# A change to a kernel

A Trainium2 kernel in Tile. Each change is traced through the code before it is run; then its result is given, and at the end why.

## The inputs

From the reference program:

~~~python
D_MODEL = 1024
BATCH = 1
SEQ = 1024
DEPTH = 1
MEM_LEN = 256
MIX_W = 512
N_BRANCH = 3
CONV_K = 3
SB_HEADS = 8
SB_HEAD_DIM = MIX_W // SB_HEADS
SB_BLOCK = 128
RWKV_HEADS = 8
RWKV_HEAD = MIX_W // RWKV_HEADS
DECAY_LORA = 64
ICLR_LORA = 64
GATE_LORA = 128
VRES_LORA = 32
DECAY_SCALE = math.exp(-0.5)
CA_HEADS = 4
CA_HEAD_DIM = D_MODEL // CA_HEADS
FFN_DIM = 2816
FFN_CONV_K = 3
RMS_EPS = 1e-6
GN_EPS = 64e-5
CONV_COLS = 3 * MIX_W
SB_COLS = 3 * MIX_W
GATE_COLS = N_BRANCH * D_MODEL
RWKV_COLS = 3 * MIX_W + DECAY_LORA + ICLR_LORA + GATE_LORA
COMB_COLS = CONV_COLS + SB_COLS + GATE_COLS + RWKV_COLS
OFF_SB = CONV_COLS
OFF_GATE = OFF_SB + SB_COLS
OFF_RWKV = OFF_GATE + GATE_COLS
kernel_name = "hybrid_gated_conv_stickbreak_rwkv7_block"
_drawn_inputs = setup_inputs
def setup_inputs(seed: int = 0) -> dict:
    key = jax.random.key(seed)
    ks = iter(jax.random.split(key, 48))
    def nrm(shape, scale):
        return jax.random.normal(next(ks), shape, jnp.float32) * scale
    def gain(shape):
        return 1.0 + nrm(shape, 0.02)
    L, Lv, D, W, F = DEPTH, DEPTH - 1, D_MODEL, MIX_W, FFN_DIM
    return {
        "x": nrm((BATCH, SEQ, D), 1.0),
        "mem": nrm((BATCH, MEM_LEN, D), 1.0),
        "norm_mix": gain((L, D)),
        "w_comb": nrm((L, D, COMB_COLS), D ** -0.5),
        "conv_w": nrm((L, CONV_K, W), 0.5),
        "mu_rwkv": jax.random.uniform(next(ks), (L, RWKV_COLS), jnp.float32),
        "w0": 0.5 + nrm((L, W), 0.5),
        "w_lora": nrm((L, DECAY_LORA, W), 0.1),
        "a0": nrm((L, W), 0.3),
        "a_lora": nrm((L, ICLR_LORA, W), 0.1),
        "g_lora": nrm((L, GATE_LORA, W), GATE_LORA ** -0.5),
        "k_k": 1.0 + nrm((L, W), 0.1),
        "k_a": 1.0 + nrm((L, W), 0.1),
        "r_k": nrm((L, RWKV_HEADS, RWKV_HEAD), 0.1),
        "lnx_w": gain((L, W)),
        "lnx_b": nrm((L, W), 0.02),
        "w_vres": nrm((Lv, D, VRES_LORA), D ** -0.5),
        "mu_vres": jax.random.uniform(next(ks), (Lv, VRES_LORA), jnp.float32),
        "v0": nrm((Lv, W), 0.3),
        "v_lora": nrm((Lv, VRES_LORA, W), 0.1),
        "branch_proj": nrm((L, N_BRANCH, W, D), W ** -0.5),
        "gate_b": nrm((L, N_BRANCH, D), 0.01),
        "w_mix_out": nrm((L, D, D), D ** -0.5),
        "norm_ca": gain((L, D)),
        "norm_mem": gain((L, D)),
        "ca_wq": nrm((L, D, D), D ** -0.5),
        "ca_wkv": nrm((L, D, 2 * D), D ** -0.5),
        "ca_wo": nrm((L, D, D), D ** -0.5),
        "norm_ffn": gain((L, D)),
        "ffn_up": nrm((L, D, 2 * F), D ** -0.5),
        "ffn_conv_w": nrm((L, FFN_CONV_K, 2 * F), 0.5),
        "ffn_conv_b": nrm((L, 2 * F), 0.02),
        "ffn_down": nrm((L, F, D), F ** -0.5),
        "norm_final": gain((D,)),
    }
def setup_inputs(seed=0):
    import zlib
    import numpy as np
    out = dict(_drawn_inputs(seed))
    spreads = {}
    factors = {'norm_mix': 2.794,
     'k_k': 8.0,
     'lnx_w': 8.0,
     'lnx_b': 8.0,
     'gate_b': 8.0,
     'norm_ca': 8.0,
     'norm_mem': 8.0,
     'norm_ffn': 5.396,
     'ffn_conv_b': 5.024,
     'norm_final': 2.842}
    for name, (base, spread) in spreads.items():
        noise = np.random.default_rng([zlib.crc32(name.encode()), seed]).standard_normal(out[name].shape)
        drawn = base * np.exp(spread * noise) if base else spread * noise
        out[name] = jnp.asarray(drawn.astype(out[name].dtype))
    for name, factor in factors.items():
        out[name] = (out[name] * factor).astype(out[name].dtype)
    return out
~~~

## The kernel

This version passes the check below. Parts that the changes do not touch are left out, as marked.

~~~python
import math
from contextlib import ExitStack
import concourse.bass as bass
import concourse.tile as tile
from concourse import mybir
from concourse.masks import make_identity
F32 = mybir.dt.float32
F32R = mybir.dt.float32r
AF = mybir.ActivationFunctionType
ALU = mybir.AluOpType
PSUM = bass.MemoryType.PSUM
DRAM = bass.MemoryType.DRAM
P = 128
D = 1024
T = 1024
KD = D // P
W = 512
MEM = 256
FF = 2816
NF = FF // P
NT = T // P
DS = math.exp(-0.5)
RMS_EPS = 1e-6
GN_EPS = 64e-5
OFF_SB = 3 * W
OFF_GATE = 6 * W
OFF_RWKV = OFF_GATE + 3 * D
SEG = 256
NSEG = T // SEG
CH = 64
CPS = SEG // CH
RIGHT = "right"
FILL_R = 22
FILL_S = 2
def hybrid_block(tc, A, out, dbg=None, stop=None):
    nc = tc.nc
    v_, s_, g_, pe = nc.vector, nc.scalar, nc.gpsimd, nc.tensor
    dma = nc.sync.dma_start
    root = ExitStack()
    def pool(stack, name, bufs=1, space=None):
        kw = dict(name=name, bufs=bufs)
        if space is not None:
            kw["space"] = space
        if space is not DRAM:
            kw["reuse_waits"] = "tile"
        return stack.enter_context(tc.tile_pool(**kw))
    def f32(ap):
        return ap.bitcast(F32)
    with root:
        const = pool(root, "const")
        pd = pool(root, "pd", 2, PSUM)
        pq = pool(root, "pq", 4, PSUM)
        dram = pool(root, "dram", 1, DRAM)
        def PD():
            return pd.tile([P, 1024], F32, name="pd")
        def PQ():
            return pq.tile([P, 512], F32, name="pq")
        gate_d = dram.tile([3, KD, P, T], F32, name="gate_d")
        y_d = dram.tile([3, P, 4, T], F32, name="y_d")
        AR_d = dram.tile([NSEG, P, 4, CPS, 2, CH], F32, name="AR_d")
        BK_d = dram.tile([NSEG, P, 4, CPS, 2, CH], F32, name="BK_d")
        v_d = dram.tile([P, 4, T], F32, name="v_d")
        bon_d = dram.tile([P, 4, T], F32, name="bon_d")
        g_d = dram.tile([P, 4, T], F32, name="g_d")
        ident = const.tile([P, P], F32, name="ident")
        make_identity(nc, ident)
        blk2 = const.tile([P, 2], F32, name="blk2")
        v_.memset(blk2, 0.0)
        v_.memset(blk2[0:64, 0:1], 1.0)
        v_.memset(blk2[64:128, 1:2], 1.0)
        bm = const.tile([P, P], F32, name="bm")
# ... lines 72 to 74 left out
        cmat = const.tile([P, P], F32, name="cmat")
        v_.scalar_tensor_tensor(cmat, bm, -1.0 / 64, ident, ALU.mult, ALU.add)
        gm = const.tile([P, P], F32, name="gm")
        g_.memset(gm, 1.0)
# ... lines 79 to 85 left out
        PC = const.tile([P, 4, 16], F32, name="PC")
        prm = const.tile([P, 78], F32, name="prm")
        prf = const.tile([P, 176], F32, name="prf")
        omm = const.tile([P, 14], F32, name="omm")
# ... lines 90 to 92 left out
        OF = {n: o for n, o, _ in prm_src}
        def flat(ap):
            n = len(ap.shape)
            names = " ".join("abcd"[:n])
            return ap.rearrange(f"{names} -> ({names})") if n > 1 else ap
        def params():
            with tc.tile_pool(name="prow", bufs=1, reuse_waits="tile") as pr:
                rows = pr.tile([78, P], F32, name="rows")
                for n, o, r in prm_src:
                    dma(rows[o:o + r, :], flat(A[n]).rearrange("(r p) -> r p", p=P))
                ps = PQ()
                pe.transpose(out=ps[:, 0:78], in_=rows, identity=ident[0:78, 0:78])
                s_.copy(prm, ps[:, 0:78])
                v_.tensor_scalar(omm, prm[:, 0:14], -1.0, 1.0, ALU.mult, ALU.add)
                cw = A["ffn_conv_w"][0]
                for half in range(2):
                    rf = pr.tile([88, P], F32, name=f"rf{half}")
                    if half == 0:
                        dma(rf, cw[0:2].rearrange("k (r p) -> (k r) p", p=P))
                    else:
                        dma(rf[0:44, :], cw[2].rearrange("(r p) -> r p", p=P))
                        dma(rf[44:88, :], A["ffn_conv_b"][0].rearrange("(r p) -> r p", p=P))
                    ps = PQ()
                    pe.transpose(out=ps[:, 0:88], in_=rf, identity=ident[0:88, 0:88])
                    s_.copy(prf[:, half * 88:half * 88 + 88], ps[:, 0:88])
        def col(name, j):
            return prm[:, OF[name] + j:OF[name] + j + 1]
        def bcast_row(pl, ap, name):
            t = pl.tile([P, D], F32, name=name)
            dma(t, ap.to_broadcast([P, D]))
            return t
        def rsqrt(pl, v, n):
            r = pl.tile([P, n], F32, name="rs", bufs=4)
            t = pl.tile([P, n], F32, name="rt", bufs=4)
            s_.activation(t, v, AF.Sqrt)
            v_.reciprocal(r, t)
            v_.tensor_tensor(t, r, r, ALU.mult)
            v_.tensor_tensor(t, t, v, ALU.mult)
            v_.tensor_scalar(t, t, -0.5, 1.5, ALU.mult, ALU.add)
            v_.tensor_tensor(r, r, t, ALU.mult)
            return r
        def rms_scale(pl, xt, gb, o):
            junk = pl.tile([P, D], F32, name="junk")
            ss = pl.tile([P, 1], F32, name="ss", bufs=4)
            s_.activation(junk, xt, AF.Square, accum_out=ss)
            xg = pl.tile([P, D], F32, name="xg", bufs=2)
            g_.tensor_tensor(xg, xt, gb, ALU.mult)
            v_.tensor_scalar(ss, ss, 1.0 / D, RMS_EPS, ALU.mult, ALU.add)
            rs = rsqrt(pl, ss, 1)
            v_.tensor_scalar(o, xg, rs, None, ALU.mult)
        def norm_T(pl, xt, gb, hi, lo, c0):
            xs = pl.tile([P, D], F32, name="xs", bufs=2)
            rms_scale(pl, xt, gb, xs)
            for b in range(2):
                ps = PQ()
                for j in range(4):
                    pe.transpose(out=ps[:, j * P:(j + 1) * P],
                                 in_=xs[:, (4 * b + j) * P:(4 * b + j + 1) * P], identity=ident)
                p3 = ps.rearrange("p (j t) -> p j t", j=4)
                h = hi[:, 4 * b:4 * b + 4, c0:c0 + P]
                s_.copy(h, p3)
                v_.tensor_tensor(lo[:, 4 * b:4 * b + 4, c0:c0 + P], p3, f32(h), ALU.subtract)
        def split_tile(pl, src, shape, lo_e="dve", tag="w", parts=2, rbufs=3):
            lo = pl.tile(shape, F32R, name=tag + "l")
            hi = pl.tile(shape, F32R, name=tag + "h")
            n = shape[1] // parts
            for q in range(parts):
                sl = slice(q * n, (q + 1) * n)
                raw = pl.tile([P, n] + list(shape[2:]), F32, name=tag + "r", bufs=rbufs)
                with tc.high_priority(offset=400):
                    dma(raw, src[:, sl])
                with tc.high_priority(offset=100):
                    s_.copy(hi[:, sl], raw)
                    (v_ if lo_e == "dve" else g_).tensor_tensor(lo[:, sl], raw, f32(hi[:, sl]),
                                                                ALU.subtract)
            return hi, lo
        def dense_fm(ps, wh, wl, xh, xl, nk, kw, half_outer=False):
            def three(k, h):
                o = ps[:, h * 512:(h + 1) * 512]
                pe.matmul(o, wh(k), xh(k, h), start=k == 0, stop=False)
                pe.matmul(o, wh(k), xl(k, h), start=False, stop=False)
                pe.matmul(o, wl(k), xh(k, h), start=False, stop=k == nk - 1)
# ... lines 175 to 189 left out
        xn_hi = xnp.tile([P, KD, T], F32R, name="xn_hi")
        xn_lo = xnp.tile([P, KD, T], F32R, name="xn_lo")
        w_comb = A["w_comb"][0].rearrange("(k p) c -> p k c", p=P)
        def proj(pl, c0, half_outer=False, **kw):
            wh, wl = split_tile(pl, w_comb[:, :, c0:c0 + P], [P, KD, P], **kw)
            ps = PD()
            dense_fm(ps, lambda k: wh[:, k, :], lambda k: wl[:, k, :],
                     lambda k, h: xn_hi[:, k, h * 512:(h + 1) * 512],
                     lambda k, h: xn_lo[:, k, h * 512:(h + 1) * 512], KD, None, half_outer)
            return ps
        wf = pool(mix, "wf", 2)
        params()
        with tc.tile_pool(name="start", bufs=1, reuse_waits="tile") as sp:
            gb = bcast_row(sp, A["norm_mix"][0:1, :], "gb")
            for i in range(NT):
                xt = sp.tile([P, D], F32, name="xt", bufs=8)
                dma(xt, A["x"][0, i * P:(i + 1) * P, :])
                norm_T(sp, xt, gb, xn_hi, xn_lo, i * P)
        def head_stats(src, st, c, tts):
            for tt in tts:
                pe.matmul(st[:, c(tt):c(tt) + 2], src(tt), blk2, start=True, stop=True)
        def bcast_T(pl, vals, tag):
            bc = pl.tile([P, 16, 64], F32, name=tag)
            s_.copy(bc, vals[:, 0:16][:, :, None].to_broadcast([P, 16, 64]))
            return bc
        with ExitStack() as st:
            wp = wf
            kp = pool(st, "kp", 1)
            lw = kp.tile([P, W], F32, name="lw")
            dma(lw[0:64, :], A["w_lora"][0])
            dma(lw[64:128, :], A["a_lora"][0])
            gw = kp.tile([P, W], F32, name="gw")
            dma(gw, A["g_lora"][0])
            rm = kp.tile([P, T], F32, name="rm")
            v_.memset(rm, 1.0)
            v_.memset(rm[:, ::CH], 0.0)
            def shifted(c, idx, tag, bufs=1, half_outer=False):
                ps = proj(wp, OFF_RWKV + c * P, half_outer)
                t = kp.tile([P, T], F32, name=tag, bufs=bufs)
                s_.activation(t, ps, AF.Identity, scale=omm[:, idx:idx + 1])
                v_.scalar_tensor_tensor(t[:, 1:T], ps[:, 0:T - 1], prm[:, idx:idx + 1],
                                        t[:, 1:T], ALU.mult, ALU.add)
                return t
# ... lines 233 to 236 left out
            def lora(w, x):
                ps = PD()
                for h in range(2):
                    pe.matmul(ps[:, h * 512:(h + 1) * 512], w, x[:, h * 512:(h + 1) * 512],
                              start=True, stop=True)
                return ps
            for p in range(4):
                cs_ = slice(p * P, (p + 1) * P)
                sg = kp.tile([P, T], F32, name="sg")
                s_.activation(sg, lora(lw[0:64, cs_], xl[0:64, :]), AF.Sigmoid,
                              bias=col("w0", p))
                a = kp.tile([P, T], F32, name="a", bufs=2)
                s_.activation(a, lora(lw[64:128, cs_], xl[64:128, :]), AF.Sigmoid,
                              bias=col("a0", p))
                gt = kp.tile([P, T], F32, name="gt")
                s_.copy(gt, lora(gw[:, cs_], xg))
                dma(g_d[:, p, :], gt)
                cs = kp.tile([P, T], F32, name="cs")
# ... lines 255 to 257 left out
                Pt = kp.tile([P, T], F32, name="Pt")
# ... lines 259 to 261 left out
                AR = kp.tile([P, 16, 2, CH], F32, name="AR")
                BK = kp.tile([P, 16, 2, CH], F32, name="BK")
                def c3(t):
                    return t.rearrange("p (c t) -> p c t", t=CH)
                k = shifted(4 + p, 4 + p, "k")
                kkr = kp.tile([P, T], F32, name="kkr")
                s_.activation(kkr, k, AF.Identity, scale=col("k_k", p))
                sq = kp.tile([P, T], F32, name="sq", bufs=2)
# ... lines 270 to 272 left out
                nv = kp.tile([P, 16], F32, name="nv", bufs=2)
                v_.tensor_copy(nv, stt[:, 0:16])
                nr = kp.tile([P, 16], F32, name="nr", bufs=2)
                s_.activation(nr, nv, AF.Sqrt)
                v_.tensor_scalar(nr, nr, 1e-30, None, ALU.max)
                ni = kp.tile([P, 16], F32, name="ni", bufs=2)
# ... lines 279 to 305 left out
                rk = kp.tile([P, T], F32, name="sq", bufs=2)
# ... lines 307 to 312 left out
                bon = kp.tile([P, T], F32, name="bon")
# ... lines 314 to 323 left out
        ftp = pool(mix, "ft", 2)
        def conv_tile(j):
            ps = proj(wf, W + j * P, lo_e="pool")
            u = ftp.tile([P, T], F32, name="ft")
            s_.copy(u, ps)
            ps = proj(wf, 2 * W + j * P, lo_e="pool")
            v_.tensor_tensor(u, ps, u, ALU.mult)
            t = ftp.tile([P, T], F32, name="ft")
            s_.activation(t, u, AF.Identity, scale=col("conv_w", 8 + j))
            v_.scalar_tensor_tensor(t[:, 1:T], u[:, 0:T - 1], col("conv_w", 4 + j), t[:, 1:T],
                                    ALU.mult, ALU.add)
            v_.scalar_tensor_tensor(t[:, 2:T], u[:, 0:T - 2], col("conv_w", j), t[:, 2:T],
                                    ALU.mult, ALU.add)
            ps = proj(wf, j * P, lo_e="pool")
            v_.tensor_tensor(t, ps, t, ALU.mult)
            dma(y_d[0][:, j, :], t)
        def gate_tile(n, j):
            ps = proj(wf, OFF_GATE + n * D + j * P, lo_e="pool")
            t = ftp.tile([P, T], F32, name="ft")
            s_.activation(t, ps, AF.Sigmoid, bias=col("gate_b", n * KD + j))
            dma(gate_d[n, j], t)
        fillers = [(lambda n=n, j=j: gate_tile(n, j)) for n in range(3) for j in range(KD)]
        fillers = fillers[:18] + [(lambda j=j: conv_tile(j)) for j in range(4)] + fillers[18:]
        def fill(n):
            for _ in range(min(n, len(fillers))):
                fillers.pop(0)()
        with ExitStack() as st:
            rp = pool(st, "rp", 1)
            S = rp.tile([P, 4, P], F32, name="S", bufs=2)
            v_.memset(S, 0.0)
            for s in range(NSEG):
                t0 = s * SEG
                AR = rp.tile([P, 4, CPS, 2, CH], F32, name="ARs")
                dma(AR.rearrange("p a c x t -> p (a c x t)"),
                    AR_d[s].rearrange("p a c x t -> p (a c x t)"))
                BK = rp.tile([P, 4, CPS, 2, CH], F32, name="BKs")
                dma(BK.rearrange("p a c x t -> p (a c x t)"),
                    BK_d[s].rearrange("p a c x t -> p (a c x t)"))
                v3 = rp.tile([P, 4, SEG + CH], F32, name="v3")
# ... lines 363 to 367 left out
                G = rp.tile([P, CPS, 8, P], F32, name="G")
# ... lines 369 to 380 left out
                n_d = dram.tile([2, 32, 32, 32], F32, name=f"n_d{s}")
                y3_d = dram.tile([3, 32, 32, 32], F32, name=f"y3_d{s}")
# ... lines 383 to 386 left out
                N = rp.tile([64, 32, 32], F32, name="slv", bufs=3)
                dma(N.rearrange("s i t -> s (i t)"), n_d.rearrange("b s i t -> (b s) (i t)"))
                Y = rp.tile([64, 32, 32], F32, name="slv", bufs=3)
                g_.memset(Y, 0.0)
                g_.memset(Y.rearrange("s i t -> s (i t)")[:, ::33], 1.0)
                for j in range(31, 0, -1):
                    n = 32 - j
                    tm = rp.tile([64, 256], F32, name="tm", bufs=2)
# ... lines 395 to 398 left out
                YT = rp.tile([32, 32, 32], F32, name="slv", bufs=3)
# ... lines 400 to 402 left out
                Y11T = rp.tile([32, 32, 32], F32, name="slv", bufs=3)
                dma(Y11T, y3_d[2].rearrange("s i t -> i s t"))
                Y22 = rp.tile([32, 32, 32], F32, name="slv", bufs=3)
# ... lines 406 to 410 left out
                Am = rp.tile([32, 32, 32], F32, name="slv", bufs=3)
# ... lines 412 to 427 left out
                ys = rp.tile([P, 4, SEG], F32, name="ys")
                for c in range(CPS):
                    BKT = rp.tile([P, 4, P], F32, name="BKT", bufs=2)
# ... lines 431 to 435 left out
                    UV = rp.tile([P, 8, 64], F32, name="UV", bufs=2)
# ... lines 437 to 441 left out
                    PCm = rp.tile([P, 4, P], F32, name="PCm")
# ... lines 443 to 452 left out
                    X = rp.tile([64, 8, 64], F32, name="X", bufs=2)
# ... lines 454 to 464 left out
                    S2 = rp.tile([P, 4, P], F32, name="S", bufs=2)
# ... lines 466 to 477 left out
                    S = S2
                cen = rp.tile([P, 4, SEG], F32, name="cen")
                sq = rp.tile([P, 4, SEG], F32, name="sqb")
# ... lines 481 to 492 left out
                nv = rp.tile([P, 16], F32, name="nv", bufs=2)
# ... lines 494 to 496 left out
                bon = rp.tile([P, 4, SEG], F32, name="bon")
                dma(bon, bon_d[:, :, t0:t0 + SEG])
                gt = rp.tile([P, 4, SEG], F32, name="gt")
                dma(gt, g_d[:, :, t0:t0 + SEG])
                for hf in range(2):
                    ps = PQ()
                    for q in range(2):
                        pr = 2 * hf + q
                        for tt in range(2):
                            pe.transpose(
                                out=ps[:, q * SEG + tt * P:q * SEG + (tt + 1) * P],
                                in_=bc[:, tt * 8 + 2 * pr:tt * 8 + 2 * pr + 2, :]
                                .rearrange("p a b -> p (a b)"), identity=ident)
                    c2 = cen[:, 2 * hf:2 * hf + 2, :].rearrange("p a t -> p (a t)")
                    v_.tensor_tensor(c2, ps, c2, ALU.mult)
                for pr in range(4):
                    g_.tensor_scalar(cen[:, pr, :], cen[:, pr, :], col("lnx_w", pr),
                                     col("lnx_b", pr), ALU.mult, ALU.add)
                g_.tensor_tensor(cen, cen, bon, ALU.add)
                v_.tensor_tensor(cen, cen, gt, ALU.mult)
                dma(y_d[2][:, :, t0:t0 + SEG], cen)
        fill(FILL_R)
        with ExitStack() as st:
            wp = wf
            sp = pool(st, "sb", 1)
            def sb_proj(p):
                ps = proj(wp, OFF_SB + 1024 + p * P)
                vf = sp.tile([P, T], F32, name="vf")
                s_.copy(vf, ps)
                vt = sp.tile([P, 8, 2, 2, 64], F32R, name=f"vt{p % 2}")
                for b in range(2):
                    ps = PQ()
                    for j in range(4):
                        pe.transpose(out=ps[:, j * P:(j + 1) * P],
# ... lines 531 to 538 left out
                for h in range(2):
                    a0, b0 = 64 * h, 64 - 64 * h
                    t = sp.tile([P, T], F32R, name=f"ks{p % 2}", bufs=2)
# ... lines 542 to 546 left out
                for h in range(2):
                    a0, b0 = 64 * h, 64 - 64 * h
                    t = sp.tile([P, T], F32R, name=f"qh{p % 2}", bufs=2)
                    u = sp.tile([P, T], F32R, name=f"ql{p % 2}", bufs=2)
# ... lines 551 to 557 left out
            def sb_att(p, vt, ks, qh, ql):
                yo = sp.tile([P, T], F32, name="yo")
                for h in range(2):
                    for m in range(4):
                        Zs = []
                        for i in (2 * m, 2 * m + 1):
# ... lines 564 to 570 left out
                            Z = sp.tile([P, T], F32, name="Z", bufs=3)
                            B = sp.tile([P, T], F32, name="B", bufs=2)
# ... lines 573 to 594 left out
                        for jj in range(m + 1):
# ... lines 596 to 601 left out
                            ah = sp.tile([P, 512], F32R, name="ah", bufs=3)
                            al = sp.tile([P, 512], F32R, name="al", bufs=3)
# ... lines 604 to 613 left out
                        tp = sp.tile([P, 256], F32, name="tp", bufs=2)
# ... lines 615 to 619 left out
            for p in range(4):
                sb_att(p, *cur)
                if p < 3:
                    cur = sb_proj(p + 1)
                fill(FILL_S)
        fill(len(fillers))
        mix.close()
        if dbg is not None:
            for nm, t in (("y", y_d), ("gate", gate_d)):
                if nm in dbg:
                    dma(dbg[nm], t)
        if stop == "mix":
            return
        hp = root.enter_context(tc.tile_pool(name="h", bufs=1, reuse_waits="tile", side=RIGHT))
        h = [hp.tile([P, D], F32, name=f"h{i}") for i in range(NT)]
        def accumulate(wp, acts, wrows, after=None):
            ws = [split_tile(wp, r, [P, D]) for r in wrows]
            n = len(acts)
            for i in range(NT):
                ps = PD()
                tk = slice(i * P, (i + 1) * P)
                for k in range(n):
                    (ah, al), (wh, wl) = acts[k], ws[k]
                    for c in range(2):
                        cs = slice(c * 512, (c + 1) * 512)
                        pe.matmul(ps[:, cs], ah[:, tk], wh[:, cs], start=k == 0, stop=False)
                        pe.matmul(ps[:, cs], ah[:, tk], wl[:, cs], start=False, stop=False)
                    for c in range(2):
                        cs = slice(c * 512, (c + 1) * 512)
                        pe.matmul(ps[:, cs], al[:, tk], wh[:, cs], start=False, stop=k == n - 1)
                v_.tensor_tensor(h[i], ps, h[i], ALU.add)
                if after is not None:
                    after(i)
        with ExitStack() as st:
            wp = pool(st, "wm", 4)
            mp = pool(st, "mg", 1)
            accp = pool(st, "mac", 1)
            acc = [accp.tile([P, T], F32, name=f"acc{j}") for j in range(KD)]
            ap = pool(st, "ma", 4)
            acts = []
            for ni, n in enumerate((0, 2, 1)):
                yh = mp.tile([P, 4, T], F32R, name="yh")
                yl = mp.tile([P, 4, T], F32R, name="yl")
                for k in range(4):
                    yr = mp.tile([P, T], F32, name="gt", bufs=3)
                    dma(yr, y_d[n][:, k, :])
                    s_.copy(yh[:, k, :], yr)
                    v_.tensor_tensor(yl[:, k, :], yr, f32(yh[:, k, :]), ALU.subtract)
                bp = A["branch_proj"][0, n].rearrange("(k p) c -> p k c", p=P)
                for j in range(KD):
                    if j % 2 == 0:
                        wh, wl = split_tile(wp, bp[:, :, j * P:(j + 2) * P], [P, 4, 2 * P])
                    gt = mp.tile([P, T], F32, name="gt", bufs=3)
                    dma(gt, gate_d[n, j])
                    ps = PD()
                    c0 = (j % 2) * P
                    dense_fm(ps, lambda k: wh[:, k, c0:c0 + P], lambda k: wl[:, k, c0:c0 + P],
                             lambda k, f: yh[:, k, f * 512:(f + 1) * 512],
                             lambda k, f: yl[:, k, f * 512:(f + 1) * 512], 4, None)
                    if ni == 0:
                        v_.tensor_tensor(acc[j], ps, gt, ALU.mult)
                    elif ni == 1:
                        v_.tensor_tensor(gt, ps, gt, ALU.mult)
                        g_.tensor_tensor(acc[j], acc[j], gt, ALU.add)
                    else:
                        v_.tensor_tensor(gt, ps, gt, ALU.mult)
                        v_.tensor_tensor(gt, acc[j], gt, ALU.add)
                        mh = ap.tile([P, T], F32R, name="mh")
                        ml = ap.tile([P, T], F32R, name="ml")
                        s_.copy(mh, gt)
                        v_.tensor_tensor(ml, gt, f32(mh), ALU.subtract)
                        acts.append((mh, ml))
                        if j == 3:
                            for i in range(NT):
                                dma(h[i], A["x"][0, i * P:(i + 1) * P, :])
                        if j % 4 == 3:
                            accumulate(wp, acts[j - 3:j + 1],
                                       [A["w_mix_out"][0, k * P:(k + 1) * P, :]
                                        for k in range(j - 3, j + 1)])
        def dbg_h(nm):
            if dbg is not None and nm in dbg:
                for i in range(NT):
                    dma(dbg[nm][i * P:(i + 1) * P, :], h[i])
        dbg_h("h1")
        if stop == "h1":
            return
        with ExitStack() as st:
            wp = pool(st, "wc", 3)
            cp = pool(st, "ca", 1)
            mk = cp.tile([P, 8, MEM], F32R, name="mk_hi")
            mkl = cp.tile([P, 8, MEM], F32R, name="mk_lo")
            mv = cp.tile([P, 2, D], F32R, name="mv_hi")
            mvl = cp.tile([P, 2, D], F32R, name="mv_lo")
            with ExitStack() as s2:
                mp = pool(s2, "memn", 1)
                mT = mp.tile([P, KD, MEM], F32R, name="mT_hi")
                mTl = mp.tile([P, KD, MEM], F32R, name="mT_lo")
                gb = bcast_row(mp, A["norm_mem"][0:1, :], "gb")
                for i in range(2):
                    mt = mp.tile([P, D], F32, name="mt", bufs=2)
                    dma(mt, A["mem"][0, i * P:(i + 1) * P, :])
                    norm_T(mp, mt, gb, mT, mTl, i * P)
                wkv = A["ca_wkv"][0].rearrange("(k p) c -> p k c", p=P)
                for c in range(16):
                    wh, wl = split_tile(wp, wkv[:, :, c * P:(c + 1) * P], [P, KD, P])
                    ps = PQ()
                    if c < 8:
                        for k in range(KD):
                            pe.matmul(ps[:, 0:MEM], wh[:, k, :], mT[:, k, :], start=k == 0,
                                      stop=False)
                            pe.matmul(ps[:, 0:MEM], wh[:, k, :], mTl[:, k, :], start=False,
                                      stop=False)
                            pe.matmul(ps[:, 0:MEM], wl[:, k, :], mT[:, k, :], start=False,
                                      stop=k == KD - 1)
                        s_.copy(mk[:, c, :], ps[:, 0:MEM])
                        v_.tensor_tensor(mkl[:, c, :], ps[:, 0:MEM], f32(mk[:, c, :]),
                                         ALU.subtract)
                    else:
                        for k in range(KD):
                            pe.matmul(ps[:, 0:MEM], wh[:, k, :], mT[:, k, :], start=k == 0,
                                      stop=False)
                            pe.matmul(ps[:, 0:MEM], wh[:, k, :], mTl[:, k, :], start=False,
                                      stop=False)
                            pe.matmul(ps[:, 0:MEM], wl[:, k, :], mT[:, k, :], start=False,
                                      stop=k == KD - 1)
                        vf = mp.tile([P, MEM], F32, name="vf", bufs=2)
                        s_.copy(vf, ps[:, 0:MEM])
                        ps = PQ()
                        for m in range(2):
                            pe.transpose(out=ps[:, m * P:(m + 1) * P], in_=vf[:, m * P:(m + 1) * P],
                                         identity=ident)
                        p3 = ps[:, 0:256].rearrange("p (m d) -> p m d", m=2)
                        hi = mv[:, :, (c - 8) * P:(c - 7) * P]
                        s_.copy(hi, p3)
                        v_.tensor_tensor(mvl[:, :, (c - 8) * P:(c - 7) * P], p3, f32(hi),
                                         ALU.subtract)
            hnp = pool(st, "hn", 1)
            hh = hnp.tile([P, KD, T], F32R, name="hn_hi")
            hl = hnp.tile([P, KD, T], F32R, name="hn_lo")
            with ExitStack() as s2:
                np_ = pool(s2, "can", 1)
                gb = bcast_row(np_, A["norm_ca"][0:1, :], "gb")
                for i in range(NT):
                    norm_T(np_, h[i], gb, hh, hl, i * P)
            ap = pool(st, "cact", 2)
            wq = A["ca_wq"][0].rearrange("(k p) c -> p k c", p=P)
            for hd in range(4):
                q = []
                for dt in range(2):
                    c = 2 * hd + dt
                    wh, wl = split_tile(wp, wq[:, :, c * P:(c + 1) * P], [P, KD, P])
                    ps = PD()
                    dense_fm(ps, lambda k: wh[:, k, :], lambda k: wl[:, k, :],
                             lambda k, f: hh[:, k, f * 512:(f + 1) * 512],
                             lambda k, f: hl[:, k, f * 512:(f + 1) * 512], KD, None,
                             half_outer=hd == 0)
                    qh = ap.tile([P, T], F32R, name="qh")
                    ql = ap.tile([P, T], F32R, name="ql")
                    s_.copy(qh, ps)
                    v_.tensor_tensor(ql, ps, f32(qh), ALU.subtract)
                    q.append((qh, ql))
                o = []
                for dt in range(2):
                    oh = ap.tile([P, T], F32R, name="oh")
                    ol = ap.tile([P, T], F32R, name="ol")
                    o.append((oh, ol))
                for f in range(2):
                    pT = [cp.tile([P, 2, 512], F32R, name=f"pT{x}") for x in range(2)]
                    for i2 in range(2):
                        ps = PQ()
                        e = cp.tile([P, 512], F32, name="e", bufs=2)
                        for x in range(2):
                            tk = slice((4 * f + 2 * i2 + x) * P, (4 * f + 2 * i2 + x + 1) * P)
                            oo = ps[:, x * 256:(x + 1) * 256]
                            for dt in range(2):
                                c = 2 * hd + dt
                                qh, ql = q[dt]
                                pe.matmul(oo, qh[:, tk], mk[:, c, :], start=dt == 0, stop=False)
                                pe.matmul(oo, qh[:, tk], mkl[:, c, :], start=False, stop=False)
                                pe.matmul(oo, ql[:, tk], mk[:, c, :], start=False, stop=dt == 1)
                        mx = cp.tile([P, 2], F32, name="mx", bufs=4)
                        v_.reduce_max(out=mx, in_=ps.rearrange("p (x m) -> p x m", x=2),
                                      axis=mybir.AxisListType.X)
                        v_.tensor_scalar(mx, mx, -1.0 / 16, None, ALU.mult)
                        sm = cp.tile([P, 2], F32, name="sm", bufs=4)
                        for x in range(2):
# ... lines 806 to 814 left out
                        for m in range(2):
                            for x in range(2):
                                pe.transpose(out=ps[:, m * 256 + x * P:m * 256 + (x + 1) * P],
                                             in_=e[:, x * 256 + m * P:x * 256 + (m + 1) * P],
                                             identity=ident)
                        p3 = ps.rearrange("p (m t) -> p m t", m=2)
                        hi = pT[0][:, :, i2 * 256:(i2 + 1) * 256]
                        s_.copy(hi, p3)
                        v_.tensor_tensor(pT[1][:, :, i2 * 256:(i2 + 1) * 256], p3, f32(hi),
                                         ALU.subtract)
                    for dt in range(2):
                        c = 2 * hd + dt
                        ps = PQ()
                        dsl = slice(c * P, (c + 1) * P)
                        for m in range(2):
                            pe.matmul(ps, mv[:, m, dsl], pT[0][:, m, :], start=m == 0, stop=False)
                            pe.matmul(ps, mv[:, m, dsl], pT[1][:, m, :], start=False, stop=False)
                            pe.matmul(ps, mvl[:, m, dsl], pT[0][:, m, :], start=False, stop=m == 1)
                        oh, ol = o[dt]
                        fs = slice(f * 512, (f + 1) * 512)
                        s_.copy(oh[:, fs], ps)
                        v_.tensor_tensor(ol[:, fs], ps, f32(oh[:, fs]), ALU.subtract)
                accumulate(wp, o, [A["ca_wo"][0, c * P:(c + 1) * P, :]
                               for c in (2 * hd, 2 * hd + 1)])
        dbg_h("h2")
        if stop == "h2":
            return
        with ExitStack() as st:
            wp = pool(st, "wu", 4)
            cp = pool(st, "ff", 1)
            hh = cp.tile([P, KD, T], F32R, name="hn_hi")
            hl = cp.tile([P, KD, T], F32R, name="hn_lo")
            with ExitStack() as s2:
                np_ = pool(s2, "ffn", 1)
                gb = bcast_row(np_, A["norm_ffn"][0:1, :], "gb")
                for i in range(NT):
                    norm_T(np_, h[i], gb, hh, hl, i * P)
            up = A["ffn_up"][0].rearrange("(k p) c -> p k c", p=P)
            ap = pool(st, "hid", 4)
            tp = pool(st, "ft2", 2)
            hp2 = pool(st, "fin", 1)
            gbf = bcast_row(hp2, A["norm_final"][None, :], "gbf")
            def final(i):
                ot = tp.tile([P, D], F32, name="u0")
                rms_scale(hp2, h[i], gbf, ot)
                dma(out[0, i * P:(i + 1) * P, :], ot)
            def up_conv(c, first, tag):
# ... lines 862 to 866 left out
                t = tp.tile([P, T], F32, name=tag)
# ... lines 868 to 876 left out
            for gi, gn in enumerate(groups):
                acts = []
                for _ in range(gn):
# ... lines 880 to 883 left out
                    ah = ap.tile([P, T], F32R, name="ah")
                    al = ap.tile([P, T], F32R, name="al")
# ... lines 886 to 892 left out
_INS = ['x', 'mem', 'norm_mix', 'w_comb', 'conv_w', 'mu_rwkv', 'w0', 'w_lora', 'a0', 'a_lora',
# ... lines 894 to 896 left out
_OUTS = [((1, T, D), 'float32')]
def kernel(**inputs):
# ... lines 899 to 905 left out
    for name in _INS:
        a = _np.ascontiguousarray(inputs[name])
        arrays[f"in_{name}_dram"] = a
        args[name] = nc.dram_tensor(f"in_{name}_dram", a.shape, _mybir.dt.from_np(a.dtype),
                                    kind="ExternalInput").ap()
    outs = [nc.dram_tensor(f"out_{i}_dram", shape, _mybir.dt.from_np(_np.dtype(dtype)),
# ... lines 912 to 917 left out
~~~

## The check

Each version is built for the chip and then run in the instruction-level simulator with its race detector on. The run must end, and the outputs must be finite and agree with the reference within bounds. A version can fail by a data race, a semaphore race, a deadlock, NaN or inf, wrong values, a read of memory that it has not written, or a refusal by the build. The simulator fills memory that was never written with NaN and refuses most reads of bytes that still belong to an earlier tile. Tile gives a tile its slot at its first write; tiles of one tag take their slots in the order in which the code first writes them, while other ready work may be reordered; a deadlock over slots is found when the kernel is built.

## Change 1, to the kernel above

~~~diff
--- before.py
+++ after.py
@@ -30,8 +30,8 @@
 CH = 64
 CPS = SEG // CH
 RIGHT = "right"
-FILL_R = 22
-FILL_S = 2
+FILL_R = 28
+FILL_S = 3
 def hybrid_block(tc, A, out, dbg=None, stop=None):
     nc = tc.nc
     v_, s_, g_, pe = nc.vector, nc.scalar, nc.gpsimd, nc.tensor
@@ -62,6 +62,8 @@
         v_d = dram.tile([P, 4, T], F32, name="v_d")
         bon_d = dram.tile([P, 4, T], F32, name="bon_d")
         g_d = dram.tile([P, 4, T], F32, name="g_d")
+        mk_d = dram.tile([P, 8, MEM], F32, name="mk_d")
+        mv_d = dram.tile([P, 2, D], F32, name="mv_d")
         ident = const.tile([P, P], F32, name="ident")
         make_identity(nc, ident)
         blk2 = const.tile([P, 2], F32, name="blk2")
@@ -198,13 +200,22 @@
                      lambda k, h: xn_lo[:, k, h * 512:(h + 1) * 512], KD, None, half_outer)
             return ps
         wf = pool(mix, "wf", 2)
-        params()
+        mst = ExitStack()
+        mnp = mst.enter_context(tc.tile_pool(name="memn", bufs=1, reuse_waits="tile", side=RIGHT))
+        mT = mnp.tile([P, KD, MEM], F32R, name="mT_hi")
+        mTl = mnp.tile([P, KD, MEM], F32R, name="mT_lo")
         with tc.tile_pool(name="start", bufs=1, reuse_waits="tile") as sp:
             gb = bcast_row(sp, A["norm_mix"][0:1, :], "gb")
             for i in range(NT):
                 xt = sp.tile([P, D], F32, name="xt", bufs=8)
                 dma(xt, A["x"][0, i * P:(i + 1) * P, :])
                 norm_T(sp, xt, gb, xn_hi, xn_lo, i * P)
+            params()
+            gb = bcast_row(sp, A["norm_mem"][0:1, :], "gbm")
+            for i in range(2):
+                xt = sp.tile([P, D], F32, name="xt", bufs=8)
+                dma(xt, A["mem"][0, i * P:(i + 1) * P, :])
+                norm_T(sp, xt, gb, mT, mTl, i * P)
         def head_stats(src, st, c, tts):
             for tt in tts:
                 pe.matmul(st[:, c(tt):c(tt) + 2], src(tt), blk2, start=True, stop=True)
@@ -342,8 +353,38 @@
             t = ftp.tile([P, T], F32, name="ft")
             s_.activation(t, ps, AF.Sigmoid, bias=col("gate_b", n * KD + j))
             dma(gate_d[n, j], t)
+        wkv = A["ca_wkv"][0].rearrange("(k p) c -> p k c", p=P)
+        def mem_k_tile(c):
+            wh, wl = split_tile(wf, wkv[:, :, c * P:(c + 1) * P], [P, KD, P], lo_e="pool")
+            ps = PD()
+            o = ps[:, 0:MEM]
+            for k in range(KD):
+                pe.matmul(o, wh[:, k, :], mT[:, k, :], start=k == 0, stop=False)
+                pe.matmul(o, wh[:, k, :], mTl[:, k, :], start=False, stop=False)
+                pe.matmul(o, wl[:, k, :], mT[:, k, :], start=False, stop=k == KD - 1)
+            t = ftp.tile([P, T], F32, name="ft")
+            s_.copy(t[:, 0:MEM], o)
+            dma(mk_d[:, c, :], t[:, 0:MEM])
+        def mem_v_tile(c):
+            cs = slice(D + c * 256, D + (c + 1) * 256)
+            w2 = [split_tile(wf, wkv[:, 4 * b:4 * b + 4, cs], [P, 4, 256], lo_e="pool")
+                  for b in range(2)]
+            ps = PD()
+            for m in range(2):
+                o = ps[:, m * 256:(m + 1) * 256]
+                mc = slice(m * P, (m + 1) * P)
+                for k in range(KD):
+                    wh, wl = w2[k // 4]
+                    pe.matmul(o, mT[:, k, mc], wh[:, k % 4, :], start=k == 0, stop=False)
+                    pe.matmul(o, mT[:, k, mc], wl[:, k % 4, :], start=False, stop=False)
+                    pe.matmul(o, mTl[:, k, mc], wh[:, k % 4, :], start=False, stop=k == KD - 1)
+            t = ftp.tile([P, T], F32, name="ft")
+            s_.copy(t[:, 0:512], ps[:, 0:512])
+            dma(mv_d[:, :, c * 256:(c + 1) * 256], t[:, 0:512].rearrange("p (m c) -> p m c", m=2))
         fillers = [(lambda n=n, j=j: gate_tile(n, j)) for n in range(3) for j in range(KD)]
-        fillers = fillers[:18] + [(lambda j=j: conv_tile(j)) for j in range(4)] + fillers[18:]
+        fillers = ([(lambda c=c: mem_k_tile(c)) for c in range(8)]
+                   + [(lambda c=c: mem_v_tile(c)) for c in range(4)]
+                   + [(lambda j=j: conv_tile(j)) for j in range(4)] + fillers)
         def fill(n):
             for _ in range(min(n, len(fillers))):
                 fillers.pop(0)()
@@ -516,6 +557,7 @@
                 v_.tensor_tensor(cen, cen, gt, ALU.mult)
                 dma(y_d[2][:, :, t0:t0 + SEG], cen)
         fill(FILL_R)
+        mst.close()
         with ExitStack() as st:
             wp = wf
             sp = pool(st, "sb", 1)
@@ -632,8 +674,8 @@
             return
         hp = root.enter_context(tc.tile_pool(name="h", bufs=1, reuse_waits="tile", side=RIGHT))
         h = [hp.tile([P, D], F32, name=f"h{i}") for i in range(NT)]
-        def accumulate(wp, acts, wrows, after=None):
-            ws = [split_tile(wp, r, [P, D]) for r in wrows]
+        def accumulate(wp, acts, wrows, after=None, tag="w"):
+            ws = [split_tile(wp, r, [P, D], tag=tag) for r in wrows]
             n = len(acts)
             for i in range(NT):
                 ps = PD()
@@ -651,17 +693,17 @@
                 if after is not None:
                     after(i)
         with ExitStack() as st:
-            wp = pool(st, "wm", 4)
+            wp = pool(st, "wm", 3)
             mp = pool(st, "mg", 1)
             accp = pool(st, "mac", 1)
             acc = [accp.tile([P, T], F32, name=f"acc{j}") for j in range(KD)]
             ap = pool(st, "ma", 4)
             acts = []
             for ni, n in enumerate((0, 2, 1)):
-                yh = mp.tile([P, 4, T], F32R, name="yh")
-                yl = mp.tile([P, 4, T], F32R, name="yl")
+                yh = mp.tile([P, 4, T], F32R, name="yh", bufs=2)
+                yl = mp.tile([P, 4, T], F32R, name="yl", bufs=2)
                 for k in range(4):
-                    yr = mp.tile([P, T], F32, name="gt", bufs=3)
+                    yr = mp.tile([P, T], F32, name="gt", bufs=2)
                     dma(yr, y_d[n][:, k, :])
                     s_.copy(yh[:, k, :], yr)
                     v_.tensor_tensor(yl[:, k, :], yr, f32(yh[:, k, :]), ALU.subtract)
@@ -669,7 +711,7 @@
                 for j in range(KD):
                     if j % 2 == 0:
                         wh, wl = split_tile(wp, bp[:, :, j * P:(j + 2) * P], [P, 4, 2 * P])
-                    gt = mp.tile([P, T], F32, name="gt", bufs=3)
+                    gt = mp.tile([P, T], F32, name="gt", bufs=2)
                     dma(gt, gate_d[n, j])
                     ps = PD()
                     c0 = (j % 2) * P
@@ -689,13 +731,13 @@
                         s_.copy(mh, gt)
                         v_.tensor_tensor(ml, gt, f32(mh), ALU.subtract)
                         acts.append((mh, ml))
-                        if j == 3:
+                        if j == 1:
                             for i in range(NT):
                                 dma(h[i], A["x"][0, i * P:(i + 1) * P, :])
-                        if j % 4 == 3:
-                            accumulate(wp, acts[j - 3:j + 1],
+                        if j % 2 == 1:
+                            accumulate(wp, acts[j - 1:j + 1],
                                        [A["w_mix_out"][0, k * P:(k + 1) * P, :]
-                                        for k in range(j - 3, j + 1)])
+                                        for k in range(j - 1, j + 1)])
         def dbg_h(nm):
             if dbg is not None and nm in dbg:
                 for i in range(NT):
@@ -704,55 +746,7 @@
         if stop == "h1":
             return
         with ExitStack() as st:
-            wp = pool(st, "wc", 3)
-            cp = pool(st, "ca", 1)
-            mk = cp.tile([P, 8, MEM], F32R, name="mk_hi")
-            mkl = cp.tile([P, 8, MEM], F32R, name="mk_lo")
-            mv = cp.tile([P, 2, D], F32R, name="mv_hi")
-            mvl = cp.tile([P, 2, D], F32R, name="mv_lo")
-            with ExitStack() as s2:
-                mp = pool(s2, "memn", 1)
-                mT = mp.tile([P, KD, MEM], F32R, name="mT_hi")
-                mTl = mp.tile([P, KD, MEM], F32R, name="mT_lo")
-                gb = bcast_row(mp, A["norm_mem"][0:1, :], "gb")
-                for i in range(2):
-                    mt = mp.tile([P, D], F32, name="mt", bufs=2)
-                    dma(mt, A["mem"][0, i * P:(i + 1) * P, :])
-                    norm_T(mp, mt, gb, mT, mTl, i * P)
-                wkv = A["ca_wkv"][0].rearrange("(k p) c -> p k c", p=P)
-                for c in range(16):
-                    wh, wl = split_tile(wp, wkv[:, :, c * P:(c + 1) * P], [P, KD, P])
-                    ps = PQ()
-                    if c < 8:
-                        for k in range(KD):
-                            pe.matmul(ps[:, 0:MEM], wh[:, k, :], mT[:, k, :], start=k == 0,
-                                      stop=False)
-                            pe.matmul(ps[:, 0:MEM], wh[:, k, :], mTl[:, k, :], start=False,
-                                      stop=False)
-                            pe.matmul(ps[:, 0:MEM], wl[:, k, :], mT[:, k, :], start=False,
-                                      stop=k == KD - 1)
-                        s_.copy(mk[:, c, :], ps[:, 0:MEM])
-                        v_.tensor_tensor(mkl[:, c, :], ps[:, 0:MEM], f32(mk[:, c, :]),
-                                         ALU.subtract)
-                    else:
-                        for k in range(KD):
-                            pe.matmul(ps[:, 0:MEM], wh[:, k, :], mT[:, k, :], start=k == 0,
-                                      stop=False)
-                            pe.matmul(ps[:, 0:MEM], wh[:, k, :], mTl[:, k, :], start=False,
-                                      stop=False)
-                            pe.matmul(ps[:, 0:MEM], wl[:, k, :], mT[:, k, :], start=False,
-                                      stop=k == KD - 1)
-                        vf = mp.tile([P, MEM], F32, name="vf", bufs=2)
-                        s_.copy(vf, ps[:, 0:MEM])
-                        ps = PQ()
-                        for m in range(2):
-                            pe.transpose(out=ps[:, m * P:(m + 1) * P], in_=vf[:, m * P:(m + 1) * P],
-                                         identity=ident)
-                        p3 = ps[:, 0:256].rearrange("p (m d) -> p m d", m=2)
-                        hi = mv[:, :, (c - 8) * P:(c - 7) * P]
-                        s_.copy(hi, p3)
-                        v_.tensor_tensor(mvl[:, :, (c - 8) * P:(c - 7) * P], p3, f32(hi),
-                                         ALU.subtract)
+            wp = pool(st, "wc", 2)
             hnp = pool(st, "hn", 1)
             hh = hnp.tile([P, KD, T], F32R, name="hn_hi")
             hl = hnp.tile([P, KD, T], F32R, name="hn_lo")
@@ -761,9 +755,10 @@
                 gb = bcast_row(np_, A["norm_ca"][0:1, :], "gb")
                 for i in range(NT):
                     norm_T(np_, h[i], gb, hh, hl, i * P)
+            cp = pool(st, "ca", 1)
             ap = pool(st, "cact", 2)
             wq = A["ca_wq"][0].rearrange("(k p) c -> p k c", p=P)
-            for hd in range(4):
+            def q_proj(hd):
                 q = []
                 for dt in range(2):
                     c = 2 * hd + dt
@@ -778,6 +773,21 @@
                     s_.copy(qh, ps)
                     v_.tensor_tensor(ql, ps, f32(qh), ALU.subtract)
                     q.append((qh, ql))
+                return q
+            def attend(hd, q):
+                c2 = slice(2 * hd, 2 * hd + 2)
+                kr = cp.tile([P, 2, MEM], F32, name="kvr", bufs=2)
+                dma(kr, mk_d[:, c2, :])
+                mk = cp.tile([P, 2, MEM], F32R, name="mk_hi", bufs=2)
+                mkl = cp.tile([P, 2, MEM], F32R, name="mk_lo", bufs=2)
+                s_.copy(mk, kr)
+                v_.tensor_tensor(mkl, kr, f32(mk), ALU.subtract)
+                vr = cp.tile([P, 2, 256], F32, name="kvr", bufs=2)
+                dma(vr, mv_d[:, :, hd * 256:(hd + 1) * 256])
+                mv = cp.tile([P, 2, 256], F32R, name="mv_hi", bufs=2)
+                mvl = cp.tile([P, 2, 256], F32R, name="mv_lo", bufs=2)
+                s_.copy(mv, vr)
+                v_.tensor_tensor(mvl, vr, f32(mv), ALU.subtract)
                 o = []
                 for dt in range(2):
                     oh = ap.tile([P, T], F32R, name="oh")
@@ -792,11 +802,10 @@
                             tk = slice((4 * f + 2 * i2 + x) * P, (4 * f + 2 * i2 + x + 1) * P)
                             oo = ps[:, x * 256:(x + 1) * 256]
                             for dt in range(2):
-                                c = 2 * hd + dt
                                 qh, ql = q[dt]
-                                pe.matmul(oo, qh[:, tk], mk[:, c, :], start=dt == 0, stop=False)
-                                pe.matmul(oo, qh[:, tk], mkl[:, c, :], start=False, stop=False)
-                                pe.matmul(oo, ql[:, tk], mk[:, c, :], start=False, stop=dt == 1)
+                                pe.matmul(oo, qh[:, tk], mk[:, dt, :], start=dt == 0, stop=False)
+                                pe.matmul(oo, qh[:, tk], mkl[:, dt, :], start=False, stop=False)
+                                pe.matmul(oo, ql[:, tk], mk[:, dt, :], start=False, stop=dt == 1)
                         mx = cp.tile([P, 2], F32, name="mx", bufs=4)
                         v_.reduce_max(out=mx, in_=ps.rearrange("p (x m) -> p x m", x=2),
                                       axis=mybir.AxisListType.X)
@@ -823,9 +832,8 @@
                         v_.tensor_tensor(pT[1][:, :, i2 * 256:(i2 + 1) * 256], p3, f32(hi),
                                          ALU.subtract)
                     for dt in range(2):
-                        c = 2 * hd + dt
                         ps = PQ()
-                        dsl = slice(c * P, (c + 1) * P)
+                        dsl = slice(dt * P, (dt + 1) * P)
                         for m in range(2):
                             pe.matmul(ps, mv[:, m, dsl], pT[0][:, m, :], start=m == 0, stop=False)
                             pe.matmul(ps, mv[:, m, dsl], pT[1][:, m, :], start=False, stop=False)
@@ -834,14 +842,20 @@
                         fs = slice(f * 512, (f + 1) * 512)
                         s_.copy(oh[:, fs], ps)
                         v_.tensor_tensor(ol[:, fs], ps, f32(oh[:, fs]), ALU.subtract)
+                return o
+            q = q_proj(0)
+            for hd in range(4):
+                o = attend(hd, q)
+                if hd < 3:
+                    q = q_proj(hd + 1)
                 accumulate(wp, o, [A["ca_wo"][0, c * P:(c + 1) * P, :]
-                               for c in (2 * hd, 2 * hd + 1)])
+                                   for c in (2 * hd, 2 * hd + 1)], tag="o")
         dbg_h("h2")
         if stop == "h2":
             return
         with ExitStack() as st:
             wp = pool(st, "wu", 4)
-            cp = pool(st, "ff", 1)
+            cp = pool(st, "hn2", 1)
             hh = cp.tile([P, KD, T], F32R, name="hn_hi")
             hl = cp.tile([P, KD, T], F32R, name="hn_lo")
             with ExitStack() as s2:
~~~

### Trace

1. The hunks in order.
 - FILL_R 22→28 and FILL_S 2→3.
 - New DRAM tiles mk_d [P,8,256] and mv_d [P,2,1024].
 - mnp on the RIGHT side with mT/mTl; params() moved after the x norms; mem norms added under new tag "gbm".
 - mem_k_tile and mem_v_tile on tags wl/wh/wr, ft and PD; filler list reordered.
 - mst.close() after fill(FILL_R).
 - accumulate gains `tag`; wm 4→3, yh/yl 1→2, gt 3→2; accumulation by pairs, h load at j == 1.
 - Old memory block removed; wc 3→2; "ca" opened after "can"; the head loop becomes q_proj/attend, with kvr and per-head mk/mv; wo uses tag "o".
 - Pool "ff" renamed "hn2".

2. Does every mem tile run before mT is freed? The list is 8 + 4 + 4 + 24 = 40. `fill(FILL_R)` pops 28: k tiles 0-7, v tiles 0-3, conv 0-3, gates 0-11. Only then does `mst.close()` run. The sb loop pops 4 × 3 = 12, the remaining gates, and the last fill pops 0. All y_d[0] and gate_d tiles are written before the mix stage reads them.

3. Does anything need prm before the moved params()? norm_T uses ident, gb and PQ; rms_scale and rsqrt use no column of prm. The first printed readers, `omm[:, idx:idx + 1]` and `col(...)`, come later. "prow" opens and closes inside "start". "gbm" differs from "gb", so it does not wait on it. Two trips, c0 = 0 and 128, write mT[:, 0:4] and [:, 4:8], covering all 8 × 256 columns of mT and mTl.

4. mem_k_tile: c = 0, 3, 7 read wkv columns 0, 384, 896 onward. For each, 24 matmuls accumulate into columns 0:256 of a PD tile, one bank, with start only at k == 0. t[:, 0:256] is written by the copy, and the DMA reads exactly that range. mk_d[:, c, :] for c = 0..7 covers the tile.

5. mem_v_tile: cs = 1024..1279 at c = 0, 1792..2047 at c = 3. Each w2 half is [P,4,256], 4 KiB, with a raw of [P,2,256], 2 KiB, matching the other wf users. Could two live tiles with wf bufs=2 stall? The two occupy both slots and the matmuls need only those; four raws pass through three slots, each freed by its copy and subtract. No later slot is needed first.

6. PSUM there: m = 0 uses columns 0:256 and m = 1 uses 256:512 of one bank. The second start clears the first group's bits. The Trainium skill's PSUM page says only bits are cleared, not data, and group 0 has had its k = 7 matmul by then, since TensorE matmuls complete in program order. The first sum survives. The output is token × feature: lhsT is mT's 128 tokens and rhs is 256 features. That is the layout the removed transposes produced, so mv_d[p, m, d] is right.

7. attend indices. At hd = 0 kr takes chunks 0,1 and at hd = 3 chunks 6,7; `mk[:, dt, :]` then equals old c = 2hd+dt. vr takes columns 256hd..256hd+255 and dsl = dt*128, giving old c*128. Both DRAM reads have their writers in steps 4 and 5, and Tile tracks those DRAM tiles. kvr is two slots, kr then vr; each is released by its hi copy and lo subtract. mk/mkl/mv/mvl are fully written before the matmuls.

8. Does early q_proj(hd+1) overwrite live q? qh/ql have 2 slots and two tiles per head; attend(hd) is the last reader and precedes q_proj(hd+1) in code. Its release depends only on attend's score matmuls. oh/ol: attend(hd+1) comes after accumulate(hd), so the slots free without a cycle. Weight tag "o" has two slots, both used by one accumulate; the next head waits for those matmuls only. In wp, tags "oh"/"ol" belong to another pool than cact's.

9. Mix stage. At ni = 2, j = 1: the branch weight holds one of three wm slots and accumulate takes the other two. j = 2 reuses the first, whose last reader was the j = 1 dense_fm. The j = 3 pair waits on the earlier accumulate. acts[j-1:j+1] gives (0,1), (2,3), (4,5), (6,7): each contribution once. h[i] is loaded at j == 1 before the first add. gt with two slots: each yr is freed by its split, and each gate tile before a third is required. yh with two slots only loosens waits. No cycle appears.

10. Space in the mix stage: wm 30, mg 64 + 8, mac 32, ma 32, h 32, const about 3.4 KiB: 201.4 against about 208. It fits.

11. Space in the attention stage is close. const printed: 4×512 + 32 + 256 + 320 + 704 + 64 = 3424 B. wc: tags w and o each 8192 + 8192 + 6144 = 22528, so 45056. hn 65536. ca: kvr 4096, mk/mv 16384, pT 8192, e 4096, mx and sm 256, so 33024. cact 32768, h 32768. The sum is 212576 against about 212,800: about 200 B spare. "can" is closed before "ca" opens, so its 24 KiB does not add. An unprinted tile in lines 806-814 or in const could matter; none is visible.

12. rp printed: S 4096, ARs and BKs 16384, v3 5120, G 16384, slv 12288, tm 2048, ys, BKT and UV 12288, PCm 2048, X 4096, cen and sqb 8192, bon and gt 8192, small 640, so 91776. Total 207840, about 5,000 B spare. The earlier RWKV stage has 107872 outside kp and about 70016 printed in kp, leaving about 34 KiB for the unprinted shifted tiles and broadcasts. That total cannot be completed, but the room is ample for several 4 KiB tiles.

13. The sb stage opens after mst.close(), so it does not carry the 16 KiB. h also goes RIGHT, after mix closes. The last change, pool "ff" to "hn2", is a name only. In the new code GpSimd touches SBUF alone (lo from raw and hi), and PSUM is read by ScalarE and VectorE.

14. Weighing: indices, initialization, slot order and PSUM groups close. The riskiest new access is attend's read of mk_d/mv_d from a computation finished inside the mix stage; step 2's count of 28 ≥ 12 and the DRAM tile tracking close it. The remaining doubt is a build refusal for space in step 11, where the printed sum fits narrowly. The forecast is a pass.

Verdict before the run: it passes the check (chance of passing: 82 in 100).

### Result

The version passed the check.

## Why change 1 passed

A near version deadlocked:

~~~text
DeadlockException: Deadlock detected!
Tile wh_10647 (needed by I-10650, InstTensorCopy from kernel.py::167) is waiting for a slot of tag 'wh' (without tag= or offset=, a tile's tag is its name) of pool 'wm' (bufs=3); all of that tag's slots are held by wh_10617, wh_10627, wh_10637.
Tile wr_10870 (needed by I-10871, InstDMACopy from kernel.py::165) is waiting for a slot of tag 'wr' (without tag= or offset=, a tile's tag is its name) of pool 'wm' (bufs=3); all of that tag's slots are held by wr_10648, wr_10652, wr_10866.
[cut]
~~~

From that version to this one:

~~~diff
--- before.py
+++ after.py
@@ -732,11 +732,11 @@
                         v_.tensor_tensor(ml, gt, f32(mh), ALU.subtract)
                         acts.append((mh, ml))
-                        if j == 3:
+                        if j == 1:
                             for i in range(NT):
                                 dma(h[i], A["x"][0, i * P:(i + 1) * P, :])
-                        if j % 4 == 3:
-                            accumulate(wp, acts[j - 3:j + 1],
+                        if j % 2 == 1:
+                            accumulate(wp, acts[j - 1:j + 1],
                                        [A["w_mix_out"][0, k * P:(k + 1) * P, :]
-                                        for k in range(j - 3, j + 1)])
+                                        for k in range(j - 1, j + 1)])
         def dbg_h(nm):
             if dbg is not None and nm in dbg:
~~~

The weakest place is `pool(st, "wm", 3)`. `accumulate` first builds one weight pair per row with `ws = [split_tile(wp, r, [P, D], tag=tag) for r in wrows]`. Every token trip then reads all of `ws`, so the earliest slot is released only after the matmuls of the last trip.

The near version passes `acts[j - 3:j + 1]`, four rows, against three slots per tag. Its message says `wh_10647` waits while `wh_10617`, `wh_10627` and `wh_10637` hold all slots. These are likely the fourth and the first three rows of one call. Even i = 0 needs all four, so nothing can free a slot. Tile reports the cycle while building, and no program exists.

The `wr` line follows: `wr_10648` and `wr_10652` are likely the two raw halves of that blocked fourth row, and `wr_10866` and the waiting `wr_10870` belong to a later split.

`if j % 2 == 1` with `acts[j - 1:j + 1]` passes two rows, which fit beside one branch weight pair. The kernel before change 1 also used four rows, but `pool(st, "wm", 4)` protected it. The rule, that tiles live together may not outnumber the tag's slots, comes from the message and the code.

On a chip. No chip run of this version is shown, and a pass in the simulator leaves that open.

The trace in hindsight. The forecast was right, and step 9 decided it: "the branch weight holds one of three wm slots and accumulate takes the other two". It counted the live weights against the slots and found the reuse order free of a cycle.

The recounted sums agree: 212576 B and 207840 B exactly, and step 10 to a tenth of a KiB, since 3424 B of const is 3.34 KiB and gives 201.3 KiB.

Steps 11 and 12 rest partly on left-out lines: the unseen tiles of the attention stage, the scan stage and "kp". Step 12's 640 B of small tiles also includes a guess. The result settles the doubt that the build might refuse for space; it does not confirm the exact totals.

To carry over. When a pool's `bufs` is lowered, count for each caller how many tiles of one tag it keeps live together, here the rows passed to `accumulate`, because every trip of its token loop reads all of them. Check that this number fits the new slot count.
